# A change to a kernel

A Trainium2 kernel in raw Bass. Each change is traced through the code before it is run; then its result is given, and at the end why.

## The inputs

From the reference program:

~~~python
D_MODEL = 2048
BATCH = 1
SEQ = 256
DEPTH = 2
N_HEADS = 32
HEAD_DIM = 64
SWA_KV_HEADS = 4
SWA_WINDOW = 128
Q_BLOCK = 128
NSA_KV_HEADS = 4
CMP_LEN = 32
CMP_STRIDE = 16
CMP_HIDDEN = 512
SEL_LEN = 64
SEL_TOPK = 16
NSA_WINDOW = 512
D_FF = 5632
CONV_WIDTH = 3
RMS_EPS = 1e-6
MASK_VALUE = -1e30
FORCE_VALUE = 1e30
N_MIXERS = 2
N_SWA_LAYERS = (DEPTH + 1) // 2
N_NSA_LAYERS = DEPTH // 2
SWA_IN = N_HEADS * HEAD_DIM + 2 * SWA_KV_HEADS * HEAD_DIM
NSA_IN = N_HEADS * HEAD_DIM + 6 * NSA_KV_HEADS * HEAD_DIM + 3 * N_HEADS
F32 = jnp.float32
kernel_name = 'hybrid_swa_sink_nsa_convffn'
_drawn_inputs = setup_inputs
def setup_inputs(seed: int = 0) -> dict:
    key = jax.random.key(seed)
    ks = iter(jax.random.split(key, 32))
    def rnd(shape, scale):
        return jax.random.normal(next(ks), shape, jnp.float32) * scale
    HD = N_HEADS * HEAD_DIM
    return {
        'x': rnd((BATCH, SEQ, D_MODEL), 1.0),
        'norm_g': 1.0 + rnd((DEPTH, 4, D_MODEL), 0.02),
        'swa_w_in': rnd((N_SWA_LAYERS, D_MODEL, SWA_IN), D_MODEL ** -0.5),
        'swa_b_in': rnd((N_SWA_LAYERS, SWA_IN), 0.02),
        'swa_sinks': rnd((N_SWA_LAYERS, N_HEADS), 0.5),
        'swa_w_o': rnd((N_SWA_LAYERS, HD, D_MODEL), HD ** -0.5),
        'swa_b_o': rnd((N_SWA_LAYERS, D_MODEL), 0.02),
        'nsa_w_in': rnd((N_NSA_LAYERS, D_MODEL, NSA_IN), D_MODEL ** -0.5),
        'nsa_cmp_pe': rnd((N_NSA_LAYERS, 2, CMP_LEN, HEAD_DIM), 0.1),
        'nsa_cmp_w1': rnd((N_NSA_LAYERS, 2, CMP_LEN * HEAD_DIM, CMP_HIDDEN), (CMP_LEN * HEAD_DIM) ** -0.5),
        'nsa_cmp_b1': rnd((N_NSA_LAYERS, 2, CMP_HIDDEN), 0.02),
        'nsa_cmp_w2': rnd((N_NSA_LAYERS, 2, CMP_HIDDEN, HEAD_DIM), CMP_HIDDEN ** -0.5),
        'nsa_cmp_b2': rnd((N_NSA_LAYERS, 2, HEAD_DIM), 0.02),
        'nsa_w_o': rnd((N_NSA_LAYERS, HD, D_MODEL), HD ** -0.5),
        'ffn_w_gate': rnd((DEPTH, D_MODEL, D_FF), D_MODEL ** -0.5),
        'ffn_w_up': rnd((DEPTH, D_MODEL, D_FF), D_MODEL ** -0.5),
        'ffn_conv_w': rnd((DEPTH, CONV_WIDTH, D_FF), CONV_WIDTH ** -0.5),
        'ffn_conv_b': rnd((DEPTH, D_FF), 0.02),
        'ffn_w_down': rnd((DEPTH, D_FF, D_MODEL), D_FF ** -0.5),
    }
def setup_inputs(seed=0):
    import zlib
    import numpy as np
    out = dict(_drawn_inputs(seed))
    spreads = {}
    factors = {'nsa_cmp_b1': 6.862, 'nsa_cmp_b2': 4.131, 'ffn_conv_b': 3.557}
    for name, (base, spread) in spreads.items():
        noise = np.random.default_rng([zlib.crc32(name.encode()), seed]).standard_normal(out[name].shape)
        drawn = base * np.exp(spread * noise) if base else spread * noise
        out[name] = jnp.asarray(drawn.astype(out[name].dtype))
    for name, factor in factors.items():
        out[name] = (out[name] * factor).astype(out[name].dtype)
    return out
~~~

## The kernel

This version passes the check below. Parts that the changes do not touch are left out, as marked.

~~~python
from contextlib import ExitStack
import numpy as np
import concourse.bass as bass
from concourse import mybir
F32 = mybir.dt.float32
F32R = mybir.dt.float32r
ALU = mybir.AluOpType
ACT = mybir.ActivationFunctionType
P = 128
S = 256
D = 2048
F = 5632
HD = 64
NH = 32
GROUPS = 4
HPG = NH // GROUPS
KT = D // P
FT = F // P
UNIT = 512
UT = UNIT // P
NF = F // UNIT
CK = 2
CW = CK * UNIT
RING = 4
CH = KT // CK
CHF = FT // CK
FC = CK * P
WINDOW = 128
CMP_LEN, CMP_STRIDE = 32, 16
NC = (S - CMP_LEN) // CMP_STRIDE + 1
EPS = 1e-6
FAR = 1e30
NO_KEY = 1e20
CAUSAL = S // 2 * 3
TT = S // P
NP = 16
KV0, Q0, O0, FF0, DN0 = 0, 1, 5, 9, 31
# ... lines 38 to 43 stand in the diff
IDLE_PRODUCTS = 11
OUT_PARTS = [(0, 2), (2, 4), (4, 6), (6, 7), (7, 8)]
def first_chunk(u):
    longer = min(max(u - DN0, 0), 4) + min(max(u - DN1, 0), 4)
    return CH * u + (CHF - CH) * longer
CHUNKS = first_chunk(UNITS)
def end_of(u):
    return first_chunk(u) + 14 if u in (O0, O1) else first_chunk(u + 1)
def halves_before(u):
    without = [b for base in (O0, DN0, O1, DN1) for b in range(base, base + 4)]
    without += [b for base in (Q0, Q1) for b in range(base, base + GROUPS)]
    return UT * sum(v not in without for v in range(u))
def attention_items(layer):
    if layer == 0:
        return [(i, "swa") for i in range(HPG)]
    return [(0, "cmp")] + [(2 * p + h, k) for p in range(HPG // 2) for k in ("sel", "win") for h in range(2)]
def attention_pairs(layer):
    if layer == 0:
        return [(2 * n, 2 * n + 1) for n in range(HPG // 2)]
    return [(0,)] + [(2 * n + 1, 2 * n + 2) for n in range(HPG)]
def attention_steps(layer):
    per, slots = len(attention_pairs(layer)), CH * UT
    last = (GROUPS - 1) * per
    final = 2 * (per + LAG + 1) - 1
    at = [[[] for _ in range(slots)] for _ in range(GROUPS - 1)] + [[[] for _ in range(LAST_SLOT + 1)]]
    for k in range(2 * (GROUPS * per + LAG + 1)):
        m, h = divmod(k, 2)
        if m < last:
            slot = FIRST_SLOT + k * slots // (2 * per)
        else:
            slot = (GROUPS - 1) * slots + FIRST_SLOT + (k - 2 * last) * (LAST_SLOT - FIRST_SLOT) // final
        host = min(slot // slots, GROUPS - 1)
        at[host][slot - host * slots].append((m, h))
    return at
def build_program(nc, x, gains, stream, b_in, b_o, sinks, conv, pe, b1, w2, b2k, b2v, w_gates, out):
    with ExitStack() as ctx:
        def sb(name, shape, dt=F32, c=ctx):
            return c.enter_context(nc.sbuf_tensor(name, [P] + shape if isinstance(shape, list) else shape, dt))
        def sem(name):
            return ctx.enter_context(nc.semaphore(name))
        sets = [ctx.enter_context(nc.psum_tensor(f"set{i}", [P, UT, 512], F32)) for i in range(2)]
        ps_scores = [sets[1][:, 0, :], sets[1][:, 1, :]]
        ps_turned = sets[1][:, 2, :]
        ps_o = sets[1][:, 3, :]
        norm_banks = [sets[0], sets[1], sets[0], sets[1], sets[1]]
        raw = sb("raw", [RING, CW])
# ... lines 90 to 96 stand in the diff
        diag = sb("diag", [TT, P])
        rnorm = sb("rnorm", [S])
        g_sb = sb("g_sb", [8, KT])
        post_sb = sb("post_sb", [5, KT])
        post_rows = sb("post_rows", [P])
        conv_sb = sb("conv_sb", [2, NF, 4 * UT])
        b_in_sb = sb("b_in_sb", [20])
        b_q = sb("b_q", [16])
        sq_x = sb("sq_x", [TT, 4])
        sq_y = sb("sq_y", [TT, 4])
        sq_total = sb("sq_total", [TT])
        root = sb("root", [TT])
        r_token = sb("r_token", [TT])
        sinks_sb = sb("sinks_sb", [NH])
        neg_sinks = sb("neg_sinks", [NH])
        b1_sb = sb("b1_sb", [2, UT])
        b2k_sb = sb("b2k_sb", [1])
        b2v_sb = sb("b2v_sb", [HD])
        pe_sb = sb("pe_sb", [2, CMP_LEN])
        eps = sb("eps", [1])
        spare = sb("spare", [1])
        with ExitStack() as c:
            hs = sb("hs", [KT, 2 * S], F32R, c)
        with ExitStack() as c:
            bo_rows = sb("bo_rows", [D], F32, c)
            gain_rows = sb("gain_rows", [D], F32, c)
            y = sb("y", [CH, TT, FC], F32, c)
        sb("hold_h", [KT * 2 * S], F32R)
        with ExitStack() as c:
            hid = sb("hid", [FT, 2 * S], F32R, c)
            gate_in = sb("gate_in", [UT, S + 2], F32, c)
            gate = sb("gate", [UT, S], F32, c)
            cw = sb("cw", [UT, 4], F32, c)
        with ExitStack() as c:
            sb("under_squares", [FT, 2 * S], F32, c)
            unread = sb("unread", [TT, UNIT], F32, c)
        with ExitStack() as c:
            out_f = sb("out_f", [KT, S], F32, c)
        with ExitStack() as c:
            with ExitStack() as c2:
                xT = sb("xT", [KT, S], F32, c2)
            with ExitStack() as c2:
                os_ = sb("os", [KT, 2 * S], F32R, c2)
            with ExitStack() as c2:
                wg_split = sb("wg_split", [KT, 2, 96], F32R, c2)
                blocks = [sb(f"blocks{i}", [KT, 2, HD], F32R, c2) for i in range(2)]
                kc_raw = sb("kc_raw", [2, 2, S], F32, c2)
            sb("hold_o", [KT * 2 * S], F32R, c)
            with ExitStack() as c2:
                qg = sb("qg", [UT, S], F32, c2)
            with ExitStack() as c2:
                block_f = sb("block_f", [KT, GROUPS * NC], F32, c2)
            with ExitStack() as c2:
                z_sb = sb("z_sb", [UNIT], F32, c2)
            sb("hold_q", [UT * S], F32, c)
            with ExitStack() as c2:
                k_raw = sb("k_raw", [2, 2, S], F32, c2)
                v_raw = sb("v_raw", [2, 2, S], F32, c2)
            with ExitStack() as c2:
                scored = sb("scored", [2, 2, CAUSAL], F32, c2)
            sb("hold_kv", [8 * S], F32, c)
            k_dup = sb("k_dup", [2, GROUPS, S], F32, c)
            v_nat = sb("v_nat", [2, TT, S], F32, c)
            kc_all = sb("kc_all", [GROUPS * 2 * NP], F32, c)
            vc_all = sb("vc_all", [GROUPS * HD], F32, c)
            repeat = sb("repeat", [HPG * NP], F32, c)
            vc_rep = sb("vc_rep", [GROUPS * HD], F32, c)
            own_head = sb("own_head", [HPG], F32, c)
            gates = sb("gates", [TT, 96], F32, c)
            dist = sb("dist", [CAUSAL], F32, c)
# ... lines 167 to 177 stand in the diff
            total = sb("total", [2, 2, TT], F32, c)
            recip = sb("recip", [2, 2, TT], F32, c)
            gate_t = sb("gate_t", [S], F32, c)
            low_c = sb("low_c", [TT, HPG], F32, c)
            sum_c = sb("sum_c", [TT, HPG], F32, c)
            with ExitStack() as c2:
                cmp_h = sb("cmp_h", [2, UT, GROUPS * NC], F32, c2)
                w2k_sb = sb("w2k_sb", [UT, P], F32, c2)
                w2v_sb = sb("w2v_sb", [UT, HD], F32, c2)
# ... lines 187 to 193 stand in the diff
        half_ready, evacuated = sem("half_ready"), sem("evacuated")
        const_in, late_in, filled = sem("const_in"), sem("late_in"), sem("filled")
        gains_in, rows_in, bo_in = sem("gains_in"), sem("rows_in"), sem("bo_in")
        x_in = [sem(f"x_in{c}") for c in range(CH)]
        post_in = sem("post_in")
        rows_turned = sem("rows_turned")
        rows_made, x_copied, kv_biased = sem("rows_made"), sem("x_copied"), sem("kv_biased")
        prepared = sem("prepared")
        x_half, x_half_turned, h_hi_half, h_half = sem("x_half"), sem("x_half_turned"), sem("h_hi_half"), sem("h_half")
        x_ready, x_turned, h_hi_ready, h_ready = sem("x_ready"), sem("x_turned"), sem("h_hi_ready"), sem("h_ready")
        x_squared, y_squared, total_sq = sem("x_squared"), sem("y_squared"), sem("total_sq")
        root_ready, r_ready, diag_ready = sem("root_ready"), sem("r_ready"), sem("diag_ready")
        r_spread, rnorm_ready = sem("r_spread"), sem("rnorm_ready")
        y_first, y_scaled = sem("y_first"), sem("y_scaled")
        k_dup_ready, v_turned, v_ready = sem("k_dup_ready"), sem("v_turned"), sem("v_ready")
        bias_ready = sem("bias_ready")
        scores_ready, scores_read, exp_ready = sem("scores_ready"), sem("scores_read"), sem("exp_ready")
        total_ready, recip_ready, probs_ready = sem("total_ready"), sem("recip_ready"), sem("probs_ready")
        probs_turned, turned_copied = sem("probs_turned"), sem("turned_copied")
        o_ready, o_hi_ready, o_read = sem("o_ready"), sem("o_hi_ready"), sem("o_read")
        cw_ready, conv_step, gate_ready = sem("cw_ready"), sem("conv_step"), sem("gate_ready")
        hid_f, hid_hi, hid_ready = sem("hid_f"), sem("hid_hi"), sem("hid_ready")
        block_built, block_hi, block_ready = sem("block_built"), sem("block_hi"), sem("block_ready")
        pads_ready, z_folded = sem("pads_ready"), sem("z_folded")
        cmp_h_ready, cleared = sem("cmp_h_ready"), sem("cleared")
        wg_hi, wg_ready, kc_done, gate_dot, kc_ready = sem("wg_hi"), sem("wg_ready"), sem("kc_done"), sem("gate_dot"), sem("kc_ready")
        vc_ready, gate_exp, gate_plus, gates_ready = sem("vc_ready"), sem("gate_exp"), sem("gate_plus"), sem("gates_ready")
        gate_half, gate_summed, gate_scaled = sem("gate_half"), sem("gate_summed"), sem("gate_scaled")
        gate_turned, q_first = sem("gate_turned"), sem("q_first")
        cmp_probs = sem("cmp_probs")
        vc_rep_done, vc_done = sem("vc_rep_done"), sem("vc_done")
        cmp_made, vc_rep_ready, v_staged, cmp_step = sem("cmp_made"), sem("vc_rep_ready"), sem("v_staged"), sem("cmp_step")
        summed, ffn_scaled = sem("summed"), sem("ffn_scaled")
        passed_dve, passed_pool = sem("passed_dve"), sem("passed_pool")
        out_ready, out_done = sem("out_ready"), sem("out_done")
        N_CONST = 9
        def items_before(layer, g=0):
            return (0 if layer == 0 else GROUPS * HPG) + g * len(attention_items(layer))
# ... lines 232 to 237 left out
        def group_pair(layer, m):
            return divmod(m, len(attention_pairs(layer)))
        def pair_heads(layer, m):
            return attention_pairs(layer)[group_pair(layer, m)[1]]
        def pair_item(layer, m):
            return attention_items(layer)[pair_heads(layer, m)[0]]
        def item(layer, m, h):
            g, n = group_pair(layer, m)
            return items_before(layer, g) + attention_pairs(layer)[n][h]
        def items_through(layer, m):
            return item(layer, m, -1) + 1
        def scaled_item(layer, m, h):
            g, n = group_pair(layer, m)
            return item(layer, m, h) if layer == 0 else item(layer, m, h) - (g + 1)
        def bias_made(layer, g, i, kind):
# ... lines 253 to 255 left out
            if g == 0:
                return before + (HPG + 1 if kind == "cmp" else i + 1)
            return before + (1 if kind == "cmp" else i + 2)
# ... lines 259 to 273 left out
        def _(sp):
            consts = [(conv_sb[:], conv), (b_in_sb[:], b_in), (sinks_sb[:], sinks.partition_broadcast(P)), (b1_sb[:], b1),
                      (b2v_sb[0:1, :], b2v)]
            for h in range(2):
                half_p = slice(h * HD, (h + 1) * HD)
# ... lines 279 to 316 left out
        def _(pool):
# ... lines 318 to 324 left out
            nc.gpsimd.tensor_tensor(fold[:], ident[:, 0:HD], ident[:, HD:P], ALU.add).then_inc(filled, 1)
# ... lines 326 to 370 left out
            def mask_values(g):
                if g > 0:
                    last_sel = g * len(attention_pairs(1)) - 2
                    pool.wait_ge(o_ready, items_through(1, last_sel))
                nc.gpsimd.tensor_tensor(vc_g[:].rearrange("p a b d -> p (a b) d"),
                                        vc_rep[:, g * HD:(g + 1) * HD].unsqueeze(1).to_broadcast([P, HPG, HD]),
                                        own_head[:].unsqueeze(2).to_broadcast([P, HPG, HD]),
                                        ALU.mult).then_inc(v_staged, 1)
            for layer in range(2):
                if layer == 1:
                    pool.wait_ge(chunk_used, first_chunk(KC1))
                    nc.gpsimd.memset(blocks[0][:, :, :, GROUPS * NC:HD].bitcast(F32), 0.0).then_inc(pads_ready, 1)
                    nc.gpsimd.memset(blocks[1][:, :, :, GROUPS * NC:HD].bitcast(F32), 0.0).then_inc(pads_ready, 1)
# ... lines 384 to 388 left out
                def normalize(m):
                    i, kind = pair_item(layer, m)
                    g, n = group_pair(layer, m)
                    if kind == "cmp":
                        return
                    pool.wait_ge(recip_ready, items_through(layer, m))
                    pool.sem_inc(passed_pool, 1)
                    ends = (0, P, CAUSAL)
                    for h, s in enumerate(pair_heads(layer, m)):
                        i, kind = attention_items(layer)[s]
                        for t in range(TT):
                            e = probs[:, m % LAG, h, ends[t]:ends[t + 1]]
                            r = recip[:, m % 2, h, t:t + 1]
                            if kind == "swa":
                                ins = nc.gpsimd.tensor_scalar(e, e, r, 1.0, ALU.mult, ALU.mult)
                            else:
                                c = 3 * HPG * g + 3 * i + {"sel": 1, "win": 2}[kind]
                                ins = nc.gpsimd.tensor_scalar(e, e, r, gates[:, t, c:c + 1], ALU.mult, ALU.mult)
                        ins.then_inc(probs_ready, 1)
                def next_bias(m):
                    g = group_pair(layer, m)[0]
                    if g == GROUPS - 1:
                        return
                    for h, s in enumerate(pair_heads(layer, m)):
                        i, kind = attention_items(layer)[s]
                        if kind == "sel":
# ... lines 415 to 417 left out
                        t = bias_c[:].rearrange("p a b n -> p (a b n)") if kind == "cmp" else bias[:, i, :]
                        nc.gpsimd.tensor_scalar(t, t, 0.25, 1.0, ALU.mult, ALU.mult).then_inc(bias_ready, 1)
                for m in range(PAIRS[layer]):
                    normalize(m)
                    next_bias(m)
                    if pair_item(layer, m)[1] == "cmp" and m > 0:
                        mask_values(group_pair(layer, m)[0])
# ... lines 425 to 432 left out
        def _(pe):
            mm = nc.tensor.matmul
            def chunk(c, last_c, g, slot, u, rhs, width, kt0, at, tile_before=None, spread=0):
                w = width
                for j in range(CK):
                    first, final = c == 0 and j == 0, c == last_c and j == CK - 1
                    r = rhs(kt0 + j)
                    def high(t):
                        cols = slice(j * UNIT + t * P, j * UNIT + (t + 1) * P)
                        return mm(sets[set_of(u)][:, t, 0:2 * w], whi[:, slot, cols], r, start=first, stop=final)
                    def low(t):
                        cols = slice(j * UNIT + t * P, j * UNIT + (t + 1) * P)
                        return mm(sets[set_of(u)][:, t, w:2 * w], wlo[:, slot, cols], r[:, 0:w], start=False, stop=False)
# ... lines 446 to 479 left out
            def token_chunk(u, k, source, c, g, tile_before=None):
                n = CHF if source is hid else CH
                for j in range(CK):
# ... lines 483 to 487 left out
                    for m, (t, i) in enumerate(turns):
# ... lines 489 to 496 left out
                        ins = mm(sets[0][:, CK * (k % 2) + t, :], source[:, kt, part], w[:, g % RING, cols],
# ... lines 498 to 552 left out
            def keep_busy():
                for _ in range(IDLE_PRODUCTS):
                    mm(sets[1][:, UT - 1, 0:P], ones[:], ident[:], start=True, stop=True)
            def spread_r(n):
# ... lines 557 to 561 left out
                mm(norm_banks[n][:, UT - 1, 0:S], ones[:], diag[:].rearrange("p a b -> p (a b)"), start=True,
                   stop=True).then_inc(r_spread, 1)
            def q_unit(u, waits=None, tile_before=None, after_chunk=None):
                g = (u - Q0) if u < O0 else (u - Q1)
                banks = [2 * (g % 2), 2 * (g % 2) + 1]
                for c in range(CH):
# ... lines 568 to 570 left out
                    for j in range(CK):
# ... lines 572 to 577 left out
                        for n, (t, i) in enumerate(turns):
# ... lines 579 to 589 left out
                            ins = mm(sets[0][:, banks[t // 2], (t % 2) * S:(t % 2 + 1) * S], w, r[:, S:2 * S] if i == 1 else r[:, 0:S],
# ... lines 591 to 596 left out
            def attention(layer, host):
# ... lines 598 to 600 left out
                def scores(m):
                    i, kind = pair_item(layer, m)
                    g = group_pair(layer, m)[0]
# ... lines 604 to 607 left out
                    if kind == "cmp":
                        b = ps_scores[0]
                        for p in range(HPG // 2):
                            pe.wait_ge(evacuated, UT * (q0 + g) + p + 1)
                            for t in range(TT):
                                ins = mm(b[:, t * P + p * 2 * NP:t * P + (p + 1) * 2 * NP], qg[:, p, t * P:(t + 1) * P],
                                         kc_all[:, g * 2 * NP:(g + 1) * 2 * NP], start=True, stop=True)
                        ins.then_inc(scores_ready, 1)
                        return
                    if kind == "swa":
                        pe.wait_ge(evacuated, UT * (q0 + g) + i // 2 + 1)
                    which = 1 if kind == "win" else 0
                    heads = [slice(h * HD, (h + 1) * HD) for h in range(2)]
                    for h, hp in enumerate(heads):
                        mm(ps_scores[h][:, P:CAUSAL], qg[hp, i // 2, P:S], k_dup[hp, which, g, :], start=True, stop=True)
                    for h, hp in enumerate(heads):
                        mm(ps_scores[h][:, 0:P], qg[hp, i // 2, 0:P], k_dup[hp, which, g, 0:P], start=True,
                           stop=True).then_inc(scores_ready, 1)
                def turn(m, h):
                    s = item(layer, m, h)
                    if s >= 1:
                        pe.wait_ge(turned_copied, s)
                    if pair_item(layer, m)[1] == "cmp":
                        pe.wait_ge(cmp_probs, group_pair(layer, m)[0] + 1)
                        for t in range(TT):
                            ins = nc.tensor.transpose(ps_turned[:, t * P:(t + 1) * P],
                                                      probs_c[:, t].rearrange("p a n -> p (a n)"), ident[:])
                    else:
                        pe.wait_ge(probs_ready, scaled_item(layer, m, h) + 1)
                        e = probs[:, m % LAG, h, :]
                        for t in range(3):
                            ins = nc.tensor.transpose(ps_turned[:, t * P:(t + 1) * P], e[:, t * P:(t + 1) * P], ident[:])
                    ins.then_inc(probs_turned, 1)
                def outputs(m):
                    i, kind = pair_item(layer, m)
                    g = group_pair(layer, m)[0]
                    p = i // 2
                    pe.wait_ge(turned_copied, items_through(layer, m))
                    starts = kind == "cmp" or kind == "sel" and p > 0
                    if starts or kind == "swa":
                        pe.wait_ge(o_read, 1 + 16 * layer + 4 * g + p)
# ... lines 649 to 665 stand in the diff
                        if LAG <= m < PAIRS[layer] + LAG and h < len(pair_heads(layer, m - LAG)):
# ... lines 667 to 673 stand in the diff
                for tt in range(TT):
                    for f in range(2):
                        ins = nc.tensor.transpose(sets[1][:, b, tt * S + f * P:tt * S + (f + 1) * P],
                                                  v_raw[:, which, f, tt * P:(tt + 1) * P], ident[:])
                ins.then_inc(v_turned, 1)
            def compress_unit(u, n, after_chunk):
                st = set_of(u)
                pe.wait_ge(block_ready, n + 1)
                pe.wait_ge(pads_ready, n + 1)
                pe.wait_ge(evacuated, UT * (before_in_set(u) + 1))
                for c in range(CH):
                    g = first_chunk(u) + c
                    pe.wait_ge(lo_ready, g + 1)
                    for j in range(CK):
                        kt = CK * c + j
                        both = blocks[n][:, kt].rearrange("p a b -> p (a b)")
                        cols = slice(j * UNIT, (j + 1) * UNIT)
                        mm(sets[st][:, 0, :], both, whi[:, g % RING, cols], start=kt == 0, stop=False)
                        ins = mm(sets[st][:, 0, :], both, wlo[:, g % RING, cols], start=False, stop=kt == KT - 1)
                    ins.then_inc(chunk_used, 1)
                    after_chunk(c)
            def fold_halves(u):
                st = set_of(u)
                pe.wait_ge(half_ready, halves_before(u + 1))
                for t in range(UT):
                    ins = mm(sets[st][:, 2, t * HD:t * HD + GROUPS * NC], z_sb[:, t * P:(t + 1) * P],
                             fold[:, 0:GROUPS * NC], start=True, stop=True)
                ins.then_inc(z_folded, 1)
            def after_wk(c):
                o = sets[set_of(WK1)][0:96, 1, :]
                if c == 0:
                    pe.wait_ge(wg_ready, 1)
                for kt in (CK * c, CK * c + 1):
                    mm(o, wg_split[:, kt, 0, :], hs[:, kt, :], start=kt == 0, stop=False)
                    ins = mm(o[:, S:2 * S], wg_split[:, kt, 1, :], hs[:, kt, 0:S], start=False, stop=kt == KT - 1)
                if c == CH - 1:
                    ins.then_inc(gate_dot, 1)
            def after_wv(c):
# ... lines 712 to 717 left out
            def after_q0(layer):
                def after(c):
                    if layer == 1 and c == CH - 1:
# ... lines 721 to 723 left out
                        mm(sets[1][:, 0, 0:GROUPS * HD], repeat[0:NC, :], vc_all[0:NC, :],
# ... lines 725 to 737 left out
                    for tt in range(TT):
                        ins = nc.tensor.transpose(ps_turned[:, S + tt * 96:S + (tt + 1) * 96],
                                                  gate_t[0:96, tt * P:(tt + 1) * P], ident[0:96, 0:96])
                    ins.then_inc(gate_turned, 1)
                    for t in range(UT):
                        ins = mm(ps_turned[:, 0:GROUPS * NC], w2k_sb[:, t, :], cmp_h[:, 0, t, :],
                                 start=t == 0, stop=t == UT - 1)
                    ins.then_inc(kc_done, 1)
                    for g in range(GROUPS):
                        o = ps_o[0:NC, g * HD:(g + 1) * HD]
                        for t in range(UT):
                            mm(o, cmp_h[:, 1, t, g * NC:(g + 1) * NC], w2v_sb[:, t, :], start=t == 0, stop=False)
                        ins = mm(o, ones[0:1, 0:NC], b2v_sb[0:1, :], start=False, stop=True)
# ... lines 751 to 803 left out
        def _(act):
            A = nc.scalar.activation
            def split(g0, more=0, turn=0):
# ... lines 807 to 810 left out
                A(whi[:, slot, :], raw[:, slot, :], ACT.Copy).then_inc(hi_ready, 1)
            def loop_terms(lp):
                return (lp[0] * lp[1], lp[0] * (lp[1] // RING * 16), lp[0] * lp[2]) if lp else (0, 0, 0)
            def unit_first_half(u, lp=None, bias_of=None, scale=1.0, width=S, by_tile=False):
# ... lines 815 to 817 left out
                if bias_of is None:
                    if scale == 1.0 and not by_tile:
                        A(half[:, st, :, 0:width], sets[st][:, :, 0:width], ACT.Copy).then_inc(half_ready, UT)
                    else:
                        for t in range(UT):
                            A(half[:, st, t, :], sets[st][:, t, 0:S], ACT.Copy, scale=scale).then_inc(half_ready, 1)
                else:
                    for t in range(UT):
                        A(half[:, st, t, :], sets[st][:, t, 0:S], ACT.Identity, bias=bias_of(t),
# ... lines 827 to 839 left out
            def load_sqrt():
                A(spare[:], eps[:], ACT.Sqrt)
            def take_root(k):
                act.wait_ge(total_sq, k + 1)
                A(root[:], sq_total[:], ACT.Sqrt, bias=eps[:], scale=1.0 / D).then_inc(root_ready, 1)
            def square_x(n, q):
# ... lines 846 to 849 left out
                for t in range(TT):
# ... lines 851 to 854 left out
                    A(unread[:, t, :].rearrange("p (a f) -> p a f", a=CK), x_sb[:, q * CK:(q + 1) * CK, t, :], ACT.Square,
                      accum_out=sq_x[:, t, q:q + 1]).then_inc(x_squared, 1)
            def high_of_h(n, gain, c):
# ... lines 858 to 861 left out
                for kt in range(CK):
# ... lines 863 to 865 left out
                    ins = A(hs[:, c * CK + kt, 0:S], norm_banks[n][:, turn_bank(c, kt), kt * S:(kt + 1) * S], ACT.Copy,
                            scale=g_sb[:, gain, c * CK + kt:c * CK + kt + 1])
                ins.then_inc(h_hi_ready, 1)
            def high_of_x(c):
                act.wait_ge(x_in[c], 16)
                for kt in range(CK):
                    k = c * CK + kt
                    ins = A(hs[:, k, 0:S], xT[:, k, :], ACT.Copy, scale=g_sb[:, 0, k:k + 1])
                ins.then_inc(h_hi_ready, 1)
            def high_of_scaled(c):
                act.wait_ge(x_ready, c + 1)
                act.wait_ge(chunk_used, first_chunk(KV0) + c + 1)
                A(hs[:, c * CK:(c + 1) * CK, 0:S], half[:, 0, (c % 2) * CK:(c % 2 + 1) * CK, :],
                  ACT.Copy).then_inc(h_hi_ready, 1)
            def bias_kv(which):
                act.wait_ge(summed, which + 1)
                t = (k_raw, v_raw)[which]
                for f in range(2):
                    b = 16 + 2 * which + f
                    A(t[:, 0, f, :], t[:, 0, f, :], ACT.Identity, bias=b_in_sb[:, b:b + 1]).then_inc(kv_biased, 1)
# ... lines 886 to 898 left out
                    high_of_scaled(c)
                unit_first_half(KV0)
                split(first_chunk(Q0) + RING - 1)
                act.wait_ge(const_in, 16 * N_CONST)
                high_of_scaled(RING - 1)
            def after_q0_split(c):
                if RING <= c < CH:
                    high_of_scaled(c)
                if c in (RING + 1, RING + 2):
                    bias_kv(c - RING - 1)
            def prenorm(n, gain, u):
                g0 = first_chunk(u)
                for c in range(CH):
                    high_of_h(n, gain, c)
                    if 1 <= c <= 5:
                        split(g0 + c + RING - 2)
                    if 2 <= c <= 5:
                        square_x(n, c - 2)
                    if c == 6:
                        take_root(2 * n)
            def y_evac(u, n, k):
                biased = O0 <= u < O0 + 4
                def evac():
                    for t in range(TT):
                        act.wait_ge(y_first if t == 0 else chunk_used, 4 * n + k + 1 if t == 0 else end_of(u))
                        src = sets[0][:, CK * (k % 2) + t, :]
                        if biased:
                            act.wait_ge(evacuated, UT * u + CK * (t + 1))
                            src = y[:, CK * k:CK * (k + 1), t, :]
                        if k > 0:
                            act.wait_ge(y_squared, 8 * n + 2 * (k - 1) + t + 1)
                        else:
                            act.wait_ge(x_squared, 8 * n + 7 + t)
                        dst = unread[:, t, :].rearrange("p (a f) -> p a f", a=CK) if biased else unread[:, t, :]
                        A(dst, src, ACT.Square, accum_out=sq_y[:, t, k:k + 1]).then_inc(y_squared, 1)
                return evac
            def attention(layer, host):
                at = attention_steps(layer)[host]
                def copy_turned(m, h):
# ... lines 938 to 949 stand in the diff
                    if kind == "cmp":
                        act.wait_ge(cmp_step, g * 6 + 3)
                        A(probs_c[:], probs_c[:], ACT.Exp, scale=-1.0).then_inc(exp_ready, 1)
                        return
                    act.wait_ge(scores_read, item(layer, m, h) + 1)
                    b = m % 2
                    ends = (0, P, CAUSAL)
                    for t in range(TT):
                        cols = slice(ends[t], ends[t + 1])
                        ins = A(probs[:, m % LAG, h, cols], scored[:, b, h, cols], ACT.Exp, bias=neg_max[:, b, h, t:t + 1],
                                scale=-1.0, accum_out=sums[:, b, h, t:t + 1])
                    if kind == "swa":
                        ins = A(sink_e[:, b, h, :], neg_max[:, b, h, :], ACT.Exp,
                                bias=sinks_sb[:, g * HPG + i:g * HPG + i + 1])
                    ins.then_inc(exp_ready, 1)
                def pair_high(m):
                    g = group_pair(layer, m)[0]
                    p = pair_item(layer, m)[0] // 2
                    act.wait_ge(o_ready, items_through(layer, m))
                    A(os_[:, g * 4 + p, 0:S], ps_o[:, 0:S], ACT.Copy).then_inc(o_hi_ready, 1)
                def step(tile):
                    for m, h in at[tile]:
                        o = m - LAG - 1
                        if h == 1 and o >= 0 and pair_item(layer, o)[1] in ("swa", "win"):
                            pair_high(o)
                        if LAG <= m < PAIRS[layer] + LAG and h < len(pair_heads(layer, m - LAG)):
                            copy_turned(m - LAG, h)
                        if m < PAIRS[layer] and h < len(pair_heads(layer, m)):
                            exponents(m, h)
                return step
            def attention_unit(u, evac, step):
                g0 = first_chunk(u)
                for tile in range(CH * UT):
                    step(tile)
                    if tile >= UT and tile % UT == 0:
                        split(g0 + RING + tile // UT - 1)
                evac()
                split(g0 + CH + RING - 1)
# ... lines 988 to 998 left out
            for layer in range(2):
# ... lines 1000 to 1002 left out
                else:
                    prenorm(2, 4, KC1)
                    def kc_evac():
                        act.dma_start(wg_raw[:], w_gates).then_inc(late_in, 16)
                        act.dma_start(w2k_sb[:, :, 0:HD], w2[:, 0]).then_inc(late_in, 16)
                        act.dma_start(w2k_sb[:, :, HD:P], w2[:, 0]).then_inc(late_in, 16)
# ... lines 1009 to 1011 left out
                    for n, u in enumerate((KS1, KW1)):
                        unit(u, lambda u=u: unit_first_half(u))
                        act.wait_ge(block_built, n + 1)
                        A(blocks[n][:, :, 0, 0:GROUPS * NC], block_f[:], ACT.Copy).then_inc(block_hi, 1)
                        if n == 0:
                            act.wait_ge(late_in, 64)
                            A(wg_split[:, :, 0, :], wg_raw[:], ACT.Copy).then_inc(wg_hi, 1)
                    for n, u in enumerate((WK1, WV1)):
                        def evac(u=u, n=n):
# ... lines 1021 to 1024 left out
                            A(z_sb[:], sets[st][:, 0, :], ACT.Copy).then_inc(half_ready, UT)
                            if n == 0:
                                act.wait_ge(gate_dot, 1)
                                A(gate_t[0:96, :], sets[st][0:96, 1, 0:S], ACT.Copy).then_inc(gate_half, 1)
                            else:
                                for w in range(2):
                                    act.wait_ge(v_turned, 2 + w)
                                    A(v_nat[:, w].rearrange("p a b -> p (a b)"), sets[1][:, 1 + 2 * w, :],
                                      ACT.Copy).then_inc(v_ready, 1)
                            act.wait_ge(z_folded, n + 1)
                            for t in range(UT):
                                ins = A(cmp_h[:, n, t, :], sets[st][:, 2, t * HD:t * HD + GROUPS * NC],
# ... lines 1037 to 1039 left out
                def after_values():
                    if layer == 0:
                        act.wait_ge(v_turned, 1)
                        A(v_nat[:, 0].rearrange("p a b -> p (a b)"), sets[1][:, 0, :], ACT.Copy).then_inc(v_ready, 1)
# ... lines 1044 to 1046 left out
                    A(gates[:].rearrange("p a b -> p (a b)"), ps_turned[:, S:S + TT * 96], ACT.Exp,
                      scale=-1.0).then_inc(gate_exp, 1)
                    act.wait_ge(cmp_made, 1)
                    for par in range(2):
                        hp = slice(par * HD, (par + 1) * HD)
                        ins = A(kc_all[hp].rearrange("p (g a n) -> p g a n", g=GROUPS, a=2)[:, :, par, 0:NC],
                                ps_turned[hp, 0:GROUPS * NC].rearrange("p (g n) -> p g n", g=GROUPS),
# ... lines 1054 to 1056 left out
                    A(vc_all[0:NC, :], ps_o[0:NC, 0:S], ACT.Copy).then_inc(vc_ready, 1)
                def q0_evac():
                    if layer == 1:
                        act.wait_ge(vc_rep_done, 1)
                        A(vc_rep[:], sets[1][:, 0, 0:GROUPS * HD], ACT.Copy).then_inc(vc_rep_ready, 1)
# ... lines 1062 to 1084 left out
                def ffn_pair(ff, lp, f, first=False):
# ... lines 1086 to 1091 left out
                    A(gate[:], gate[:], ACT.Silu).then_inc(gate_ready, 1)
# ... lines 1093 to 1097 left out
                    A(hid[:, bass.ds(f * UT, UT), 0:S], gate[:], ACT.Copy).then_inc(hid_hi, 1)
# ... lines 1099 to 1107 left out
            for c in range(CH):
                act.wait_ge(x_turned, CH * 4 + c + 1)
                A(out_f[:, c * CK:(c + 1) * CK, :].rearrange("p a s -> p (a s)"), norm_banks[4][:, c % UT, :],
                  ACT.Copy).then_inc(out_ready, 1)
        @block.vector
        def _(dve):
# ... lines 1114 to 1133 left out
            def add_halves(u, dst, lp=None, scale=None, width=S):
                _, more_e = loop_terms(lp)
                st = set_of(u)
                for t in range(UT):
                    dve.wait_ge(half_ready, more_e + (halves_before(u) + t + 1))
                    b, h = sets[st][:, t, width:2 * width], half[:, st, t, 0:width]
# ... lines 1140 to 1179 left out
            def scale_x(c):
                if c >= 2:
                    dve.wait_ge(h_ready, CH + c - 1)
                for kt in range(CK):
                    k = c * CK + kt
                    ins = V.scalar_tensor_tensor(half[:, 0, (c % 2) * CK + kt, :], xT[:, k, :], g_sb[:, 0, k:k + 1],
                                                 rnorm[:], ALU.mult, ALU.mult)
                ins.then_inc(x_ready, 1)
            def low_of_scaled(c):
                dve.wait_ge(h_hi_ready, CH + c + 1)
                V.tensor_tensor(hs[:, c * CK:(c + 1) * CK, S:2 * S], half[:, 0, (c % 2) * CK:(c % 2 + 1) * CK, :],
# ... lines 1191 to 1214 left out
            def after_q0_split(c):
# ... lines 1216 to 1223 left out
                if c == RING + 3:
                    dve.wait_ge(const_in, 16 * N_CONST)
                    V.tensor_scalar(b_q[:], b_in_sb[:, 0:16], -HD ** -0.5, None, ALU.mult).then_inc(o_read, 1)
# ... lines 1227 to 1315 left out
            def attention(layer, host):
                at = attention_steps(layer)[host]
                def add_bias(m, h):
                    g, n = group_pair(layer, m)
                    i, kind = attention_items(layer)[attention_pairs(layer)[n][h]]
                    b = m % 2
                    dve.wait_ge(scores_ready, item(layer, m, h) + 1)
                    dve.wait_ge(bias_ready, bias_made(layer, g, i, kind))
                    if kind == "cmp":
# ... lines 1325 to 1338 left out
                    ends = (0, P, CAUSAL)
                    for t in range(TT):
                        cols = slice(ends[t], ends[t + 1])
                        ins = V.tensor_tensor_reduce(
                            out=scored[:, b, h, cols], in0=ps_scores[h][:, cols], in1=bias[:, i, cols], scale=1.0,
                            scalar=neg_sinks[:, g * HPG + i:g * HPG + i + 1] if kind == "swa" else NO_KEY,
                            op0=ALU.add, op1=ALU.min, accum_out=neg_max[:, b, h, t:t + 1])
                    ins.then_inc(scores_read, 1)
                def reciprocals(m):
                    g = group_pair(layer, m)[0]
                    i, kind = pair_item(layer, m)
                    b = m % 2
                    dve.wait_ge(exp_ready, items_through(layer, m))
                    if kind == "cmp":
# ... lines 1353 to 1357 left out
                        dve.wait_ge(recip_ready, items_through(layer, m))
# ... lines 1359 to 1364 left out
                    if m >= 2 and pair_item(layer, m - 2)[1] != "cmp":
# ... lines 1366 to 1369 left out
                    if kind == "swa":
# ... lines 1371 to 1375 left out
                def pair_low(m):
                    g = group_pair(layer, m)[0]
                    p = pair_item(layer, m)[0] // 2
                    dve.wait_ge(o_hi_ready, 16 * layer + 4 * g + (p + 1))
                    at_pair = os_[:, g * 4 + p, :]
                    V.tensor_tensor(at_pair[:, S:2 * S], ps_o[:, 0:S], at_pair[:, 0:S].bitcast(F32),
                                    ALU.subtract).then_inc(o_read, 1)
                def step(tile):
                    for m, h in at[tile]:
# ... lines 1385 to 1391 left out
                        o = m - LAG - 1
                        if o >= 0 and pair_item(layer, o)[1] in ("swa", "win"):
# ... lines 1394 to 1414 left out
            def duplicate(which):
                for j in range(GROUPS):
                    src = k_raw[(j % 2) * HD:(j % 2) * HD + HD, which, j // 2, :]
                    for h in range(2):
                        ins = V.tensor_copy(k_dup[h * HD:(h + 1) * HD, which, j, :], src)
                ins.then_inc(k_dup_ready, 1)
            def build_blocks(n):
                for j in range(GROUPS):
                    hp = (j % 2) * HD
                    for par in range(2):
                        a = kc_raw[hp:hp + HD, n, j // 2, par:par + 1]
                        kv = bass.AP(tensor=a.tensor, offset=a.offset, ap=[a.ap[0], [2, KT], [CMP_STRIDE, NC]])
                        emb = pe_sb[hp:hp + HD, n, par:CMP_LEN:2].unsqueeze(2).to_broadcast([HD, KT, NC])
                        ins = V.tensor_tensor(block_f[par * HD:(par + 1) * HD, :, j * NC:(j + 1) * NC], kv, emb, ALU.add)
                ins.then_inc(block_built, 1)
            for layer in range(2):
# ... lines 1431 to 1467 left out
                def q_evac(u):
                    g = u - q0
                    for half_unit in range(2):
# ... lines 1471 to 1475 left out
                        if layer == 1:
                            V.scalar_tensor_tensor(qg[:, 2 * half_unit:2 * half_unit + 2, :],
                                                   bank.rearrange("p (t s) -> p t s", t=2), -HD ** -0.5, row_of_r(2),
                                                   ALU.mult, ALU.mult).then_inc(evacuated, 2)
                            continue
                        for k in range(2):
                            t = 2 * half_unit + k
                            V.tensor_scalar(qg[:, t, :], bank[:, k * S:(k + 1) * S], -HD ** -0.5,
# ... lines 1484 to 1548 left out
def kernel(**a):
# ... lines 1550 to 1557 left out
    hd, kd = NH * HD, GROUPS * HD
    win0, win1 = a["swa_w_in"][0], a["nsa_w_in"][0]
    parts = []
    for layer in range(2):
# ... lines 1562 to 1571 left out
    arrays = {
# ... lines 1573 to 1581 left out
        "w2": a["nsa_cmp_w2"][0].reshape(2, UT, P, HD).transpose(2, 0, 1, 3),
# ... lines 1583 to 1588 left out
    for name, v in arrays.items():
        arrays[name] = v = np.ascontiguousarray(v)
        args[name] = nc.dram_tensor(f"in_{name}", v.shape, mybir.dt.from_np(v.dtype), kind="ExternalInput").ap()
    out = nc.dram_tensor("out_y", [P, KT, S], F32, kind="ExternalOutput").ap()
# ... lines 1593 to 1596 left out
~~~

## The check

Each version is built for the chip and then run in the instruction-level simulator with its race detector on. The run must end, and the outputs must be finite and agree with the reference within bounds. A version can fail by a data race, a semaphore race, a deadlock, NaN or inf, wrong values, a read of memory that it has not written, or a refusal by the build. The simulator fills memory that was never written with NaN and refuses most reads of bytes that still belong to an earlier tile. The race detector takes semaphore waits and drains, with what follows from them, as order. Queue order serves between TensorE's matmuls and transposes, except in the row-tile case below; on another engine it does not order a compute instruction's write after an earlier compute instruction's read, whatever the distance. It also counts as data races, when nothing orders them, two engines on one PSUM bank and 32-partition quadrant, reads included; two matmuls from different row tiles of one tiling mode into one bank and quadrant; and two Pool instructions in which different Q7 cores both read or both write the same 16 partitions, the cores being counted from each operand's start partition. A wait on an engine's compute instruction covers its earlier compute instructions. Most reads of SBUF or PSUM bytes last written under another tensor's name are refused, padding included.

## Change 1, to the kernel above

~~~diff
--- before.py
+++ after.py
@@ -38,6 +38,7 @@
 KC1, KS1, KW1, WK1, WV1, Q1, O1, FF1, DN1 = 35, 36, 37, 38, 39, 40, 44, 48, 70
 UNITS = 74
 LAG = 2
+HELD = 4
 FIRST_SLOT = 3
 LAST_SLOT = 47
 PAIR_ORDER = [(0, c) for c in range(6)] + [(1, c) for c in range(6)] + [(0, 6), (0, 7), (1, 6), (1, 7)]
@@ -90,7 +91,11 @@
         whi = sb("whi", [RING, CW], F32R)
         wlo = sb("wlo", [RING, CW], F32R)
         x_sb = sb("x_sb", [CH, TT, FC])
-        half = sb("half", [2, UT, S])
+        with ExitStack() as c:
+            half = sb("half", [2, UT, S], F32, c)
+        with ExitStack() as c:
+            probs = sb("probs", [LAG, 2, CAUSAL], F32, c)
+        sb("hold_half", [2 * UT * S])
         ones = sb("ones", [P])
         ident = sb("ident", [P])
         fold = sb("fold", [HD])
@@ -167,11 +172,10 @@
             bias = sb("bias", [HPG, CAUSAL], F32, c)
             bias_c = sb("bias_c", [TT, HPG, NP], F32, c)
             with ExitStack() as c2:
-                probs = sb("probs", [LAG, 2, CAUSAL], F32, c2)
-                turned = sb("turned", [2, 2, CAUSAL], F32, c2)
+                turned = sb("turned", [HELD, 2, CAUSAL], F32, c2)
             with ExitStack() as c2:
                 wg_raw = sb("wg_raw", [KT, 96], F32, c2)
-            sb("hold_s", [(4 + 2 * LAG) * CAUSAL], F32, c)
+            sb("hold_s", [2 * HELD * CAUSAL], F32, c)
             neg_max = sb("neg_max", [2, 2, TT], F32, c)
             sums = sb("sums", [2, 2, TT], F32, c)
             sink_e = sb("sink_e", [2, 2, TT], F32, c)
@@ -187,7 +191,7 @@
             with ExitStack() as c2:
                 vc_g = sb("vc_g", [UT, 2, HD], F32, c2)
                 probs_c = sb("probs_c", [TT, HPG, NP], F32, c2)
-                turned_c = sb("turned_c", [S], F32, c2)
+                turned_c = sb("turned_c", [2, S], F32, c2)
         rows = nc.dram_tensor("rows", [5, D], F32, kind="Internal").ap()
         raw_in = [sem(f"raw_in{i}") for i in range(RING)]
         hi_ready, lo_ready, chunk_used = sem("hi_ready"), sem("lo_ready"), sem("chunk_used")
@@ -649,17 +653,17 @@
                     if starts:
                         if kind == "cmp":
                             pe.wait_ge(v_staged, g + 1)
-                        ins = mm(ps_o[:, 0:S], vc_g[:, p].rearrange("p b d -> p (b d)"), turned_c[:],
+                        ins = mm(ps_o[:, 0:S], vc_g[:, p].rearrange("p b d -> p (b d)"), turned_c[:, g % 2, :],
                                  start=True, stop=False)
                     if kind == "cmp":
                         ins.then_inc(o_ready, 1)
                         return
                     v = v_nat[:, 1 if kind == "win" else 0, :, g * HD:(g + 1) * HD]
                     for h in range(2):
-                        mm(ps_o[h * HD:(h + 1) * HD, 0:S], v[:, 0, :], turned[:, m % 2, h, 0:S], start=kind == "swa",
+                        mm(ps_o[h * HD:(h + 1) * HD, 0:S], v[:, 0, :], turned[:, m % HELD, h, 0:S], start=kind == "swa",
                            stop=False)
                     for h in range(2):
-                        mm(ps_o[h * HD:(h + 1) * HD, P:S], v[:, 1, :], turned[:, m % 2, h, S:CAUSAL], start=False,
+                        mm(ps_o[h * HD:(h + 1) * HD, P:S], v[:, 1, :], turned[:, m % HELD, h, S:CAUSAL], start=False,
                            stop=kind != "sel").then_inc(o_ready, 1)
                 def before(tile):
                     for m, h in at[tile]:
@@ -667,7 +671,9 @@
                             turn(m - LAG, h)
                         if h == 0 and m < PAIRS[layer]:
                             scores(m)
-                        if h == 0 and LAG + 1 <= m:
+                        if h == 0 and LAG + 1 <= m and pair_item(layer, m - LAG - 1)[1] != "sel":
+                            if pair_item(layer, m - LAG - 1)[1] == "win":
+                                outputs(m - LAG - 2)
                             outputs(m - LAG - 1)
                 return before
             def turn_values(which, b):
@@ -938,12 +944,12 @@
                     act.wait_ge(probs_turned, item(layer, m, h) + 1)
                     if pair_item(layer, m)[1] == "cmp":
                         if m > 0:
-                            act.wait_ge(o_ready, items_through(layer, m - 2))
-                        A(turned_c[:], ps_turned[:, 0:S], ACT.Copy).then_inc(turned_copied, 1)
+                            act.wait_ge(o_ready, items_through(layer, m - HELD))
+                        A(turned_c[:, group_pair(layer, m)[0] % 2, :], ps_turned[:, 0:S], ACT.Copy).then_inc(turned_copied, 1)
                         return
-                    if m >= 2:
-                        act.wait_ge(o_ready, items_through(layer, m - 2))
-                    A(turned[:, m % 2, h, :], ps_turned[:, 0:CAUSAL], ACT.Copy).then_inc(turned_copied, 1)
+                    if m >= HELD:
+                        act.wait_ge(o_ready, items_through(layer, m - HELD))
+                    A(turned[:, m % HELD, h, :], ps_turned[:, 0:CAUSAL], ACT.Copy).then_inc(turned_copied, 1)
                 def exponents(m, h):
                     g, n = group_pair(layer, m)
                     i, kind = attention_items(layer)[attention_pairs(layer)[n][h]]
~~~

### Trace

1. The hunks, in order.
 - Constants: `HELD = 4` is added.
 - `half` ([2, UT, S], 2048 floats) goes into a released stack. `probs` ([2, 2, 384], 1536 floats) takes the same bytes, and `hold_half` (2048) keeps the space.
 - `probs` leaves the `hold_s` region. `turned` grows to [4, 2, 384], and `hold_s` becomes 2*4*384.
 - `turned_c` becomes [2, S].
 - PE `outputs` indexes `turned_c[:, g % 2]` and `turned[:, m % HELD]`.
 - PE `before` skips sel outputs and issues them just ahead of the win outputs.
 - ACT `copy_turned` writes slots m % 4 and g % 2, and waits on `o_ready` for m-4.

2. Space. `hold_s` was (4+4)*384 = 3072 floats and is still 3072. `hold_half` equals the old `half`. The final overlay is vc_g 512 + probs_c 256 + turned_c 512 = 1280 floats, against cmp_h 480 + w2k 512 + w2v 256 = 1248, so the attention branch may grow by 128 bytes.
 That branch adds up as 8192 + 1024 + 2048 + 2048 + 1024 + 128 + 256 + 128 + 256 + 8 + 192 + 384 + 3072 + 256 + 3072 + 40 + 256 + 32 + 1280 = 23696 floats, or 94784 bytes. The FFN branch is 22528 + 1032 + 1024 + 16 = 24600 floats, or 98400 bytes. The peak is set by the FFN branch and does not move.

3. Is `half` live while `probs` is live? The printed uses of `half` are `unit_first_half`, `add_halves`, `scale_x`, `high_of_scaled` and `low_of_scaled`. `halves_before` excludes the Q, O and DN units. The scaled copies end at c = 7 inside Q0.
 Layer 0 attention starts after the first tile of group 0 of q is evacuated, because `scores` waits `evacuated` at UT*(q0+g)+i//2+1. The Q0 products need the scaled `hs`, so the last `low_of_scaled` comes earlier on the DVE.

4. Is the first `probs` write ordered after those reads? ACT runs `act.wait_ge(scores_read, ...)` before the Exp. That DVE increment covers the earlier DVE reads and writes of `half`. ACT's own read in `high_of_scaled` is covered through `h_hi_ready`, which `low_of_scaled` waits for. In layer 1, `add_halves` of the last units that use `half` also precedes the first `scores_read` on the DVE. No open pair appears.

5. The other direction: FF0 rewrites `half` after attention. The last readers of `probs` are the PE transposes, and ACT has waited `probs_turned` for the last item in `copy_turned`. The PE waited `probs_ready` first, so Pool's in-place writes are covered too. Every printed read of `half` follows a write of `half` in its own unit, so no read meets bytes last named `probs`.

6. Reuse of `probs` slot m % 2. At step (m, h), ACT runs `copy_turned(m - LAG, h)`, which waits `probs_turned`, and then `exponents(m, h)`. Layer 1, m=4: pair 2, head 0 has been turned before slot 0, head 0 is rewritten. Where m-2 is cmp, the slot was last read for m-4, turned two steps earlier. This is safe.

7. `wg_raw` (1536 floats) now lies on `turned` slots 0 and 1. Its DMA is issued from ACT in `kc_evac`. ACT has by then waited `o_ready` for all of layer 0 in `pair_high(15)`, so the PE reads of `turned` are finished. In layer 1 the first write is `copy_turned(1)` into slot 1. It waits `probs_turned`, which chains through Pool's `recip_ready` and ACT's `exp_ready` to the DVE's `scores_read`. The `wg_raw` reads precede that; ACT's own reaches it through `wg_hi` and the DVE's low part, feeding `wg_ready`, `gate_dot` and the gates. The DVE line that waits `wg_hi` is left out, but `wg_ready` is what the PE waits for.

8. `turned` slots by hand, layer 1. Pair kinds per nine are cmp, sel, win, sel, win, sel, win, sel, win.
 - m=1, 2, 3: slots 1, 2, 3, no wait, first use in this layer; layer 0's readers are covered as in step 7.
 - m=4: slot 0, waits items_through(0).
 - m=5: slot 1, waits items_through(1), the sel pair. The PE issues outputs(1) with outputs(2) at step 5, and turn(5) belongs to step 7.
 - m=35: slot 3, waits for pair 31, a sel issued with 32 at step 35; turn(35) is at step 37.
 In general outputs(m-4) is issued at PE step m at the latest, two steps before the copy that needs it. There is neither a cycle nor an overwrite. In layer 0 no pair is sel, so outputs keep their old places.

9. Are any sel outputs lost or doubled? Steps run to m=38. m-3 = 35 is win, so outputs(34) then outputs(35). The pair before a win is always sel. cmp pairs 0, 9, 18 and 27 run alone. The order of `o_ready` increments is unchanged, so `items_through` values still name the same instructions.

10. PSUM. cmp starts `ps_o` for p=0; sel and win then add. For p>0, outputs(sel) starts with `start=True` over all 128 output partitions after `pe.wait_ge(o_read, 1 + 16 * layer + 4 * g + p)`. The clear is still first in the bank, as the Trainium skill's PSUM page requires of an accumulation group. The sel and win products all contract over 128 partitions, so their new adjacency brings in no different row tiles. ACT reads `ps_o` only after the win pair's `o_ready`.

11. `turned_c`. At m=9, slot 1 is written after items_through(5). Slot 0 is still being read by group 0's later sel outputs, but that is another slot. At m=18, slot 0 is rewritten after items_through(14), past pair 7, the last reader of group 0. At m=27, slot 1 is rewritten after items_through(23), past pair 16. Slot 1 also covers w2v bytes; their PE reads in `after_q0` precede the transpose that `probs_turned` signals.
 Its tail lies over `unread`/`gate` bytes. FF0 finished them long before, and the later users come after ACT's `pair_high(35)` wait.

12. Does deferral deadlock Pool? `mask_values(g)` waits items_through(9g-2). That sel pair now comes at PE step 9g+2, one step later. For g=1, Pool stops after normalize(9) until PE step 11. PE step 11 needs turn(9), cmp, which waits `cmp_probs` from the DVE. It needs scores(11), whose bank wait is left out but can concern only readers of pair 10 or earlier. It needs outputs(7) and outputs(8), with `turned_copied` through pair 8.

13. None of these needs normalize(10). add_bias(10) needs group 1's bias, which `next_bias` makes during group 0, ahead of this block on Pool. reciprocals(10) refers to pair 8, normalized already; reciprocals(11) refers to pair 8 too, because pair 9 is cmp. turn(10), the first to need normalize(10), is at step 12, after the releasing outputs. outputs(9), which waits `v_staged`, is also at step 12. The margin shrinks but does not vanish. `vc_g` is still rewritten only after its last sel reader.

14. Legality. The new operands are fp32 SBUF slices with unit inner step. The moving read of `turned_c[:, g % 2, :]` keeps 256 columns, and the ACT destination has the same shape as its PSUM source.

15. Weighing. The riskiest new items are the shared bytes of `half` and `probs`, closed by the `scores_read` wait on entry and `probs_turned` on exit, and the later release of `mask_values`, closed because turn(9g+1) follows outputs(9g-1) on the PE. Some waits in omitted lines leave a small doubt. The forecast is a pass.

Verdict before the run: it passes the check (chance of passing: 88 in 100).

### Result

The version passed the check. It also gave the right result on a Trainium2 chip.

## Why change 1 passed

A near version failed with a data race:

~~~text
RaceCondition: Single-core race (core 0)
WRITE(turned_c) without proper synchronization with prior op READ(turned_c) which is PE instruction #6605, but this WRITE is only synchronized with PE instructions through #6600.
Prior Instruction I-5980 :  PE Matmult wait:S[o_read]>=20 out=[dt.float32@set1_set+1536:[[2048, 128], [1, 256]]] in=[dt.float32@turned_c_set:[[256, 128], [1, 256]], dt.float32@vc_g_set+384:[[512, 128], [1, 128]]] start_tensor_calc=True stop_tensor_calc=False tile_size=(128, 128) tile_position=(0, 0) 
[cut]
~~~

From that version to this one:

~~~diff
--- before.py
+++ after.py
@@ -192,5 +192,5 @@
                 vc_g = sb("vc_g", [UT, 2, HD], F32, c2)
                 probs_c = sb("probs_c", [TT, HPG, NP], F32, c2)
-                turned_c = sb("turned_c", [S], F32, c2)
+                turned_c = sb("turned_c", [2, S], F32, c2)
         rows = nc.dram_tensor("rows", [5, D], F32, kind="Internal").ap()
         raw_in = [sem(f"raw_in{i}") for i in range(RING)]
@@ -654,5 +654,5 @@
                         if kind == "cmp":
                             pe.wait_ge(v_staged, g + 1)
-                        ins = mm(ps_o[:, 0:S], vc_g[:, p].rearrange("p b d -> p (b d)"), turned_c[:],
+                        ins = mm(ps_o[:, 0:S], vc_g[:, p].rearrange("p b d -> p (b d)"), turned_c[:, g % 2, :],
                                  start=True, stop=False)
                     if kind == "cmp":
@@ -946,5 +946,5 @@
                         if m > 0:
                             act.wait_ge(o_ready, items_through(layer, m - HELD))
-                        A(turned_c[:], ps_turned[:, 0:S], ACT.Copy).then_inc(turned_copied, 1)
+                        A(turned_c[:, group_pair(layer, m)[0] % 2, :], ps_turned[:, 0:S], ACT.Copy).then_inc(turned_copied, 1)
                         return
                     if m >= HELD:
~~~

The easiest place to break is `turned_c` at a group change. Deferral moves group 0's last sel outputs, pair 7, to PE step 11, beside `outputs(8)`. That step issues `turn(9)`, `scores(11)`, then `outputs(7)`. The ACT copy of cmp pair 9 waits for `probs_turned` and, with `HELD = 4`, only for `items_through(layer, 5)`. Neither covers pair 7.

The near version had one `turned_c`, so that copy could overwrite what pair 7 still reads. Its message names this read: `wait:S[o_read]>=20` is 1 + 16 + 0 + 3, so g = 0 and p = 3, and `vc_g_set+384` is p = 3. Order reached #6600; #6605 is the read. The four score products of pair 11 fit between them, so #6600 is likely the last transpose of `turn(9)`.

Here `turned_c[:, g % 2, :]` sends group 1 to slot 1. Slot 0 is rewritten at m = 18 after items_through(14), and slot 1 at m = 27 after items_through(23), past their last readers, pairs 7 and 16. Before the change, one buffer sufficed because the copy waited for m - 2 = 7.

The deciding rule comes from the check: semaphore waits order ACT's write after PE's read. The simulator and the chip both passed.

The trace in hindsight. Step 11 decided it: it found pair 7's late read and the separate slot, though step 15 ranked other places as riskier.

Step 8, "waits for pair 31, a sel issued with 32 at step 35": pair 31 = 27 + 4 is win, issued after pair 30 at step 34. The slot stays safe.

Step 11, "FF0 finished them long before": `unread` is written again by `square_x` in `prenorm(2, 4, KC1)`, on ACT itself.

Step 12, "Pool stops after normalize(9)": `next_bias(9)` also runs before `mask_values`.

Steps 3 to 5, 7, 12 and 13 rested partly on left-out lines. The pass settles, for the checker, the `half`/`probs` overlay, the `wg_raw` overlay and the Pool wait; the chip run shows a right result.

To carry over. When a change defers a reader and lengthens the buffer rotation, recount every buffer guarded by the same wait, including one that was not rotated, at each group change: some wait ahead of the write must still cover the deferred last reader, or the next write must go to another slot.
